# A change to a kernel

A Trainium2 kernel in Tile. Each change is traced through the code before it is run; then its result is given, and at the end why.

## The inputs

From the reference program:

~~~python
D_MODEL = 1024
BATCH = 1
SEQ = 256
DEPTH = 2
DEEPNORM_ALPHA = (2.0 * DEPTH) ** 0.25
DEEPNORM_BETA = (8.0 * DEPTH) ** -0.25
LN_EPS = 1e-5
N_ATTN_HEADS = 8
REL_BUCKETS = 32
REL_MAX_DIST = 2048
A_HEADS = 8
A_HEAD_DIM = D_MODEL // 16
A_WIDTH = A_HEADS * A_HEAD_DIM
A_PATTERNS = ((128, 1), (512, 4), (2048, 16))
A_BLOCK = 128
B_HEADS = 4
B_HEAD_DIM = D_MODEL // 8
B_WIDTH = B_HEADS * B_HEAD_DIM
B_CHUNK = 128
B_CONV = 4
AB_AQ = 0
AB_AK = AB_AQ + A_WIDTH
AB_AV = AB_AK + A_WIDTH
AB_BQ = AB_AV + A_WIDTH
AB_BK = AB_BQ + B_WIDTH
AB_BV = AB_BK + B_WIDTH
AB_BO = AB_BV + B_WIDTH
AB_BI = AB_BO + B_WIDTH
AB_BF = AB_BI + B_HEADS
AB_PROJ = AB_BF + B_HEADS
AB_MIX = A_WIDTH + B_WIDTH
C_HEADS = 8
C_GROUPS = 2
C_HPG = C_HEADS // C_GROUPS
C_HEAD_DIM = D_MODEL // 8
C_WIDTH = C_HEADS * C_HEAD_DIM
CMP_BLOCK = 32
CMP_STRIDE = 16
CMP_HIDDEN = 256
SLC_BLOCK = 64
SLC_TOP_N = 16
WIN = 512
C_QBLOCK = 64
C_OFF_KV = C_WIDTH
C_PROJ = C_OFF_GATE + 3 * C_HEADS
CHUNK = 64
def setup_inputs(seed=0):
    out = dict(first_inputs(seed))
    for name, value in second_inputs(seed + 1).items():
        if name != "x":
            out[name + "_2"] = value
    return out
def setup_inputs(seed=0):
    import zlib
    import numpy as np
    out = dict(_drawn_inputs(seed))
    spreads = {}
    factors = {'rel_bias': 4.0,
     'ab_head_norm': 6.595,
     'c_gate_b': 8.0,
     'c_cmp_pos': 3.538,
     'moe_br_g': 6.474,
     'moe_br_e': 8.0,
     'b_gate_2': 4.577,
     'gla_norm_g_2': 7.397,
     'sgu_ln_g_2': 7.342,
     'sgu_ln_b_2': 8.0,
     'sgu_b_2': 7.096}
    for name, (base, spread) in spreads.items():
        noise = np.random.default_rng([zlib.crc32(name.encode()), seed]).standard_normal(out[name].shape)
        drawn = base * np.exp(spread * noise) if base else spread * noise
        out[name] = jnp.asarray(drawn.astype(out[name].dtype))
    for name, factor in factors.items():
        out[name] = (out[name] * factor).astype(out[name].dtype)
    return out
~~~

## The kernel

This version passes the check below. Parts that the changes do not touch are left out, as marked.

~~~python
import math
from contextlib import ExitStack
import numpy as np
import concourse.bacc as _bacc
import concourse.bass as bass
import concourse.tile as _tile
from concourse import mybir
from concourse._compat import with_exitstack
from concourse.bass_utils import run_bass_kernel_spmd
F32 = mybir.dt.float32
F32R = mybir.dt.float32r
F16 = mybir.dt.float16
# ... lines 13 to 19 left out
PSUM = bass.MemoryType.PSUM
DRAM = bass.MemoryType.DRAM
P = 128
T = 256
D = 1024
KD = 8
# ... lines 26 to 29 left out
N_POOL = 19
POOL_U = ()
# ... lines 32 to 40 left out
def f32(ap):
    return ap.bitcast(F32)
def load_w(K, src, first=0):
    r = [None, None]
    for h in (first, 1 - first):
        r[h] = K.ring.tile([P, 2048], F32, name="w", tag="w")
        K.nc.sync.dma_start(r[h], src[:, h * 2048:(h + 1) * 2048])
    return r
def load_wk(K, src, first=0):
    return [w.rearrange("p (k c) -> p k c", k=4) for w in load_w(K, src, first)]
def split(K, srcs, shape, eng=None):
    eng = eng or K.nc.vector
    wh = K.spl.tile([P] + list(shape), F32R, name="wh", tag="wh")
    wl = K.spl.tile([P] + list(shape), F32R, name="wl", tag="wl")
    n = shape[0] // len(srcs)
    for i, src in enumerate(srcs):
        s = slice(i * n, (i + 1) * n)
        K.nc.scalar.copy(wh[:, s], src)
        eng.tensor_sub(wl[:, s], src, f32(wh[:, s]))
    return wh, wl
def proj_x(K, xh, xl, w, ncg, evac, engs="v"):
    nc = K.nc
    for cg in range(ncg):
        wh, wl = split(K, [v[:, :, cg * P:(cg + 1) * P] for v in w], [KD, P],
                       nc.gpsimd if engs[cg % len(engs)] == "g" else nc.vector)
        ps = K.ps.tile([P, T], F32, name="px", tag="ps")
        for k in range(KD):
            nc.tensor.matmul(ps, wh[:, k], xh[:, k], start=(k == 0), stop=False)
            nc.tensor.matmul(ps, wh[:, k], xl[:, k], start=False, stop=False)
        for k in range(KD):
            nc.tensor.matmul(ps, wl[:, k], xh[:, k], start=False, stop=(k == KD - 1))
        evac(cg, ps)
def mm_t(K, ps, xh, xl, w, n, order=(0, 2, 4, 6)):
    nc = K.nc
    for k0 in order:
        first, last = k0 == order[0], k0 == order[-1]
        wh, wl = split(K, [w[k0 // 4][:, k0 % 4:k0 % 4 + 2]], [2, n])
        for t in range(2):
            tt = slice(t * P, (t + 1) * P)
            for k in range(k0, k0 + 2):
                nc.tensor.matmul(ps[t], xh[:, k, tt], wh[:, k - k0], start=first and k == k0, stop=False)
                nc.tensor.matmul(ps[t], xl[:, k, tt], wh[:, k - k0], start=False, stop=False)
            for k in range(k0, k0 + 2):
                nc.tensor.matmul(ps[t], xh[:, k, tt], wl[:, k - k0], start=False,
                                 stop=last and k == k0 + 1)
def proj_t(K, xh, xl, w, n, evac):
    ps = [K.ps.tile([P, n], F32, name=f"pt{t}", tag="ps") for t in range(2)]
# ... lines 88 to 94 stand in the diff
    for t in range(2):
        tt = slice(t * P, (t + 1) * P)
        for i in range(len(ws)):
            ps = K.ps.tile([P, n], F32, name=f"pt{t}", tag="ps")
            for k in range(KD):
                wh, wl = (a[:, k % st] for a in sp[i][k // st])
                nc.tensor.matmul(ps, xh[:, k, tt], wh, start=(k == 0), stop=False)
# ... lines 102 to 110 stand in the diff
    for k in range(KD):
        nc.tensor.matmul(ps, wl[:, k], xh[:, k], start=False, stop=(k == KD - 1))
def out_proj(K, yh, yl, src, order=(0, 2, 4, 6)):
    nc = K.nc
    ps = []
    for n in range(2):
        w = load_wk(K, src[n], order[0] // 4)
        ps.append([K.ps.tile([P, 512], F32, name=f"po{n}{t}", tag="ps") for t in range(2)])
        if n == 0:
            mm_t(K, ps[n], yh, yl, w, 512, order)
            continue
        sp = [split(K, [w[k0 // 4][:, k0 % 4:k0 % 4 + 2]], [2, 512]) for k0 in order]
        for t in range(2):
            tt = slice(t * P, (t + 1) * P)
            for i, k0 in enumerate(order):
                for k in (k0, k0 + 1):
                    wh, wl = sp[i][0][:, k - k0], sp[i][1][:, k - k0]
                    nc.tensor.matmul(ps[n][t], yh[:, k, tt], wh, start=(k == order[0]), stop=False)
                    nc.tensor.matmul(ps[n][t], yl[:, k, tt], wh, start=False, stop=False)
                    nc.tensor.matmul(ps[n][t], yh[:, k, tt], wl, start=False, stop=(k == order[-1] + 1))
    return ps
def rstd_of(K, var, n, nm):
    r = K.small.tile([P, n], F32, name="rs" + nm, tag="rs" + nm)
    K.nc.vector.tensor_scalar_add(r, var, EPS)
    K.nc.gpsimd.tensor_tensor(r, r, K.mhalf[:, :n], OP.pow)
    return r
def ln_core(K, z, t, width=1024):
    nc = K.nc
    nb = width // 512
    st = K.small.tile([P, nb, 6], F32, name="bst", tag=f"bst{nb}")
    for b in range(nb):
        nc.vector.bn_stats(st[:, b], z[:, b * 512:(b + 1) * 512])
    mv = K.small.tile([P, 2], F32, name="bmv", tag="bmv")
    nc.vector.bn_aggr(mv, st)
    r = rstd_of(K, mv[:, 1:2], 1, "ln")
    nmr = K.small.tile([P, 1], F32, name="nmr", tag="nmr")
    nc.vector.scalar_tensor_tensor(nmr, mv[:, 0:1], -1.0, r, op0=OP.mult, op1=OP.mult)
    return r, nmr
def make_xt(K, h, x32=None):
    nc = K.nc
    xh = K.xt.tile([P, KD, T], F32R, name="xh", tag="xh")
    xl = K.xt.tile([P, KD, T], F32R, name="xl", tag="xl")
    for t in range(2):
        tt = slice(t * P, (t + 1) * P)
        for k in range(0, KD, 4):
            pool = K.pa if (k // 4 + t) % 2 else K.psu
            ps = pool.tile([P, 4, P], F32, name="pxt", tag="pa" if pool is K.pa else "psu")
            for j in range(4):
                nc.tensor.transpose(ps[:, j], h[:, t, (k + j) * P:(k + j + 1) * P], K.ident)
            nc.scalar.copy(xh[:, k:k + 4, tt], ps)
            nc.vector.tensor_sub(xl[:, k:k + 4, tt], ps, f32(xh[:, k:k + 4, tt]))
            if x32 is not None:
                nc.scalar.copy(x32[:, k:k + 4, tt], ps)
# ... lines 164 to 168 left out
def layer_norm(K, z, gi, need_xt=True, x32=None, both=False):
    nc = K.nc
    gb, bb = K.affine(gi)
    halves = [slice(0, 512), slice(512, 1024)]
    for t in range(2):
        if t and both:
            jk = K.spl.tile([P, D], F32, name="jk", tag="wh")
            mv = K.small.tile([P, 2], F32, name="lnm", tag="lnm")
            nc.scalar.activation(jk, z[:, t], AF.Copy, accum_out=mv[:, 0:1])
            nc.vector.tensor_scalar_mul(mv[:, 0:1], mv[:, 0:1], -1.0 / D)
            nc.scalar.activation(jk, z[:, t], AF.Square, bias=mv[:, 0:1], accum_out=mv[:, 1:2])
            r = K.small.tile([P, 2], F32, name="lnr", tag="lnr")
            nc.vector.tensor_scalar(r[:, 0:1], mv[:, 1:2], 1.0 / D, EPS, op0=OP.mult, op1=OP.add)
            nc.gpsimd.tensor_tensor(r[:, 0:1], r[:, 0:1], K.mhalf[:, :1], OP.pow)
            nc.vector.tensor_mul(r[:, 1:2], r[:, 0:1], mv[:, 0:1])
            for i, bs in enumerate(halves):
                nc.scalar.activation(z[:, t, bs], z[:, t, bs], AF.Identity, bias=r[:, 1:2], scale=r[:, 0:1])
                eng = nc.vector if i == 0 else nc.gpsimd
                eng.tensor_mul(z[:, t, bs], z[:, t, bs], gb[:, bs])
                eng.tensor_add(z[:, t, bs], z[:, t, bs], bb[:, bs])
            continue
        st = K.small.tile([P, 2, 6], F32, name="bst", tag="bst2")
        for b, bs in enumerate(halves):
            nc.vector.bn_stats(st[:, b], z[:, t, bs])
        mv = K.small.tile([P, 2], F32, name="bmv", tag="bmv")
        nc.vector.bn_aggr(mv, st)
        r = rstd_of(K, mv[:, 1:2], 1, "ln")
        nc.vector.scalar_tensor_tensor(z[:, t], z[:, t], mv[:, 0:1], gb, op0=OP.subtract, op1=OP.mult)
        for bs in halves:
            K.normed = nc.vector.scalar_tensor_tensor(z[:, t, bs], z[:, t, bs], r, bb[:, bs],
                                                      op0=OP.mult, op1=OP.add)
    return z, make_xt(K, z, x32) if need_xt else None
def mixer_ab(K, xh, xl, load_consts):
    nc = K.nc
    with ExitStack() as c:
        pool = c.enter_context(K.tc.tile_pool(name="mab", bufs=1))
        wk = c.enter_context(K.tc.tile_pool(name="mabw", bufs=2))
        wg = K.ring.tile([P, 2048], F32, name="w", tag="w").rearrange("p (k c) -> p k c", c=64)[:, 0:KD]
        nc.sync.dma_start(wg, K.A["ab_wg"])
# ... lines 208 to 211 left out
        wq = load_wk(K, K.A["ab_w"][3])
# ... lines 213 to 215 left out
        pg = K.ps.tile([64, T], F32, name="pg", tag="ps")
        proj_small(K, xh, xl, wg, 64, pg)
# ... lines 218 to 221 left out
        nc.scalar.activation(gi, pg[0:4], AF.Identity, bias=gbias[0:4])
        nc.scalar.activation(gf, pg[32:36], AF.Identity, bias=gbias[32:36])
# ... lines 224 to 226 left out
        nc.scalar.activation(e, e, AF.Ln, bias=1.0)
# ... lines 228 to 241 left out
        nc.scalar.activation(sc[:, 128:], M[:, 128:], AF.Exp, bias=m1, scale=-1.0)
# ... lines 243 to 245 left out
        for ch in range(2):
            s = slice(ch * P, (ch + 1) * P)
            pc = K.pa.tile([P, 12], F32, name="pc", tag="pa")
            nc.tensor.transpose(pc[:, 0:4], r[:, s], K.ident[0:4, 0:4])
            nc.tensor.transpose(pc[:, 4:8], em[:, s], K.ident[0:4, 0:4])
            if ch == 1:
                nc.tensor.transpose(pc[:, 8:12], sc[:, s], K.ident[0:4, 0:4])
# ... lines 253 to 256 left out
        def conv(c2, w):
            def evac(cg, ps):
# ... lines 259 to 261 left out
                nc.scalar.copy(xp[:, 3:], ps)
# ... lines 263 to 268 left out
            proj_x(K, xh, xl, w, 4, evac)
# ... lines 270 to 273 left out
        w = load_wk(K, K.A["ab_w"][0])
        proj_x(K, xh, xl, w, 4, lambda cg, ps: nc.scalar.mul(qT[:, cg], ps, 0.125))
        conv(1, load_wk(K, K.A["ab_w"][4]))
        nc.sync.dma_start(K.h, K.A["x"])
        bias = K.ring.tile([P, 2048], F32, name="w", tag="w").rearrange("p (h t) -> p h t", t=T)
        nc.sync.dma_start(bias, K.A["biasraw"])
        nc.vector.tensor_add(bias, bias, cab[:, 5 * P:].unsqueeze(1).to_broadcast([P, 8, T]))
        PT = mem[1][:, 0:1024].rearrange("p (c h t) -> p c h t", c=2, h=4)
        wkc = pool.tile([P, 4], F32, name="gwk")
        for h in range(4):
            pm = K.pa.tile([P, T], F32, name="pm", tag="pa")
            nc.tensor.matmul(pm, cab[0:4, (h + 1) * P:(h + 2) * P], M, start=True, stop=True)
            for ch in range(2):
                nc.vector.tensor_sub(PT[:, ch, h], cab[:, 0:P], pm[:, ch * P:(ch + 1) * P])
                nc.scalar.activation(PT[:, ch, h], PT[:, ch, h], AF.Exp, bias=cols[:, ch, h:h + 1])
# ... lines 289 to 293 left out
        w = load_wk(K, K.A["ab_w"][5])
        proj_t(K, xh, xl, w, 512,
               lambda t, ps: nc.scalar.copy(bv[:, t, :, 0:128], ps.rearrange("p (h v) -> p h v", h=4)))
        scale = 128.0 ** -0.5
        ktok = mem[1][:, 1024:1536].rearrange("p (h k) -> p h k", h=4)
        pk = K.pa.tile([P, 4, P], F32, name="pk", tag="pa")
        for h in range(4):
            nc.tensor.transpose(pk[:, h], bqk[:, 4 + h, 0:P], K.ident)
        nc.scalar.copy(ktok, pk)
        Cst = mem[0][:, 1040:1560].rearrange("p (h v) -> p h v", h=4)
        for h in range(4):
            vw = wk.tile([P, 130], F32, name="vw")
            nc.vector.tensor_scalar_mul(vw, bv[:, 0, h], wkc[:, h:h + 1])
            pC = K.pa.tile([P, 130], F32, name="pC", tag="pa")
            nc.tensor.matmul(pC, ktok[:, h], vw, start=True, stop=True)
            nc.scalar.copy(Cst[:, h], pC)
        qs = mem[1][:, 1536:2048].rearrange("p (h t) -> p h t", h=4)
        pq = K.pa.tile([P, 4, P], F32, name="pqs", tag="pa")
# ... lines 312 to 315 left out
        for ch in range(2):
            s = slice(ch * P, (ch + 1) * P)
            pS = K.pa.tile([P, 4, P], F32, name="pS", tag="pa")
# ... lines 319 to 346 left out
        w = load_wk(K, K.A["ab_w"][1])
        proj_x(K, xh, xl, w, 4, lambda cg, ps: nc.scalar.copy(kT[:, cg], ps))
        w = load_wk(K, K.A["ab_w"][2])
        proj_t(K, xh, xl, w, 512, lambda t, ps: nc.scalar.copy(av[:, t], ps))
        yh = K.yt.tile([P, KD, T], F32R, name="yh", tag="yh")
        yl = K.yt.tile([P, KD, T], F32R, name="yl", tag="yl")
        def attention(hpp):
            PTs = []
            for i in range(2):
# ... lines 356 to 358 left out
                for t in range(2):
                    nk = P * (t + 1)
                    tt = slice(t * P, (t + 1) * P)
                    ps = K.psu.tile([P, 2, nk], F32, name="pl", tag="psu")
# ... lines 363 to 366 left out
                    softmax_rows(K, wk, s, ps, bias[:, 4 * hpp + i:4 * hpp + i + 3:2, T - nk:], 2)
                    pt = K.pa.tile([P, 2, t + 1, P], F32, name="ptr", tag="pa")
                    for a in range(2):
                        for kt in range(t + 1):
                            nc.tensor.transpose(pt[:, a, kt], s[:, a, kt * P:(kt + 1) * P], K.ident)
                    nc.scalar.copy(PTa[:, :, 0:t + 1, tt], pt)
            for a in range(2):
                hp = 2 * hpp + a
                po = K.pa.tile([P, T], F32, name="po", tag="pa")
# ... lines 376 to 382 left out
                nc.scalar.copy(yh[:, hp], po)
                nc.vector.tensor_sub(yl[:, hp], po, f32(yh[:, hp]))
        def gated():
# ... lines 386 to 388 left out
            w = load_wk(K, K.A["ab_w"][6])
            proj_t(K, xh, xl, w, 512, lambda t, ps: nc.scalar.activation(bo[:, t], ps, AF.Sigmoid))
            for ch in range(2):
# ... lines 392 to 395 left out
                py = K.ps.tile([P, 4, P], F32, name="py", tag="ps")
                for h in range(4):
                    nc.tensor.transpose(py[:, h], hs[:, ch, h], K.ident)
                nc.scalar.copy(yh[:, 4:8, s], py)
# ... lines 400 to 403 left out
    return yh, yl
def softmax_rows(K, wk, s, ps, bias, n, gate=None):
    nc = K.nc
    nc.vector.tensor_add(s, ps, bias)
    nm = wk.tile([P, n], F32, name="nm", tag=f"nm{n}")
    sm = wk.tile([P, n], F32, name="sm", tag=f"sm{n}")
    nc.vector.tensor_reduce(nm, s, AX.X, OP.max, negate=True)
    for i in range(n):
        nc.scalar.activation(s[:, i], s[:, i], AF.Exp, bias=nm[:, i:i + 1], accum_out=sm[:, i:i + 1])
    nc.vector.reciprocal(sm, sm)
    if gate is not None:
        nc.vector.tensor_mul(sm, sm, gate)
    nc.vector.tensor_scalar_mul(s[:, 0], s[:, 0], sm[:, 0:1])
    for i in range(1, n):
        nc.scalar.mul(s[:, i], s[:, i], sm[:, i:i + 1])
def mixer_c(K, xh, xl):
    nc, A = K.nc, K.A
    with ExitStack() as c:
        pool = c.enter_context(K.tc.tile_pool(name="mc", bufs=1))
        wk = c.enter_context(K.tc.tile_pool(name="mcw", bufs=2))
        mem = [K.yt.tile([P, 2048], F32, name="mem" + n, tag=n) for n in ("yh", "yl")]
        def sm(shape, name, dt=F32):
            return pool.tile([P] + list(shape), dt, name=name)
        bias = sm([8, T], "biasc")
        nc.sync.dma_start(bias, A["biasraw"])
        mc = K.ring.tile([P, 2048], F32, name="w", tag="w")[:, 0:T]
        nc.sync.dma_start(mc, A["c_mc"])
        nc.vector.tensor_add(bias, bias, mc.unsqueeze(1).to_broadcast([P, 8, T]))
        cb = sm([2, 8, 16], "cb")
        nc.sync.dma_start(cb, A["c_cbias"])
        cm = sm([2, 2, 16], "cm")
        nc.sync.dma_start(cm, A["c_cmask"])
        for t in range(2):
            nc.vector.tensor_add(cb[:, t], cb[:, t], cm[:, 0, t].unsqueeze(1).to_broadcast([P, 8, 16]))
        pos = sm([2, 32], "pos")
        nc.sync.dma_start(pos, A["c_pos"])
        w2 = mem[0][:, 1536:2048].rearrange("p (a c n) -> p a c n", a=2, c=2)
        nc.sync.dma_start(w2, A["c_w2"])
        gb = pool.tile([24, 1], F32, name="gbc")
        nc.sync.dma_start(gb, A["c_gb"])
        wg = K.ring.tile([P, 2048], F32, name="w", tag="w")[:, 0:192].rearrange("p (k c) -> p k c", c=24)
        nc.sync.dma_start(wg, A["c_wg"])
# ... lines 446 to 462 stand in the diff
            proj_x(K, xh, xl, w, 4, lambda cg, ps: nc.scalar.mul(qT[:, 4 * b + cg], ps, P ** -0.5))
        for b in range(2):
            proj_x(K, xh, xl, wkv[b], 2, lambda cg, ps, b=b: nc.scalar.copy(kT[:, b, cg], ps))
        q_proj(0)
        cT = mem[0][:, 0:1024].rearrange("p (c t) -> p c t", c=4)
        w = load_wk(K, A["c_w"][2])
        proj_x(K, xh, xl, w, 4, lambda cg, ps: nc.scalar.copy(cT[:, cg], ps))
        hid = sm([2, 2, 32], "hid")
        kc = sm([32], "kc")
        vc = sm([2, P], "vc")
        for kd in range(2):
            tp = mem[1][:, kd * 1024:(kd + 1) * 1024].rearrange("p (c n) -> p c n", c=32)
            nc.vector.memset(tp[:, :, 30:32], 0.0)
            for o in range(2):
                nc.vector.tensor_add(
                    tp[:, 16 * o:16 * o + 16, 0:30].rearrange("p c (g n) -> p c g n", g=2),
                    cT[:, 2 * kd:2 * kd + 2, 16 * o:16 * o + 240].rearrange("p g (n c) -> p c g n", c=16),
                    pos[:, kd, 16 * o:16 * o + 16].unsqueeze(2).unsqueeze(3).to_broadcast([P, 16, 2, 15]))
            ph = K.ps.tile([P, T], F32, name="ph", tag="ps")
            for b in range(4):
                w1 = K.ring.tile([P, 2048], F32, name="w", tag="w")
                nc.sync.dma_start(w1, A["c_w1"][kd, b])
                w1 = w1.rearrange("p (c n) -> p c n", c=8)
                for j in range(8):
                    q = 32 * (j % 4)
                    nc.tensor.matmul(ph[q:q + 32], tp[:, 8 * b + j], w1[:, j],
                                     start=(b == 0 and j < 4), stop=(b == 3 and j >= 4))
            part = pool.tile([P, T], F32, name="part", tag="gT")
            nc.scalar.copy(part, ph)
            for cc in range(2):
                pq = K.ps.tile([P, 32], F32, name="pq", tag="ps")
                nc.tensor.matmul(pq, part[:, cc * P:(cc + 1) * P], K.c_qsum, start=True, stop=True)
                nc.scalar.activation(hid[:, kd, cc], pq, AF.Gelu_apprx_tanh)
        pk = K.ps.tile([P, 32], F32, name="pkc", tag="ps")
        for cc in range(2):
            nc.tensor.matmul(pk, w2[:, 0, cc], hid[:, 0, cc], start=(cc == 0), stop=(cc == 1))
        nc.scalar.copy(kc, pk)
        hr = mem[0][:, 1024:1536].rearrange("p (c g j n) -> p c g j n", c=2, g=2, j=4)
        nc.vector.memset(hr, 0.0)
        for cc in range(2):
            for j in range(4):
                nc.vector.tensor_copy(hr[:, cc, :, j, 0:15],
# ... lines 505 to 510 left out
        nc.scalar.copy(vc, pv)
        yh = K.yt.tile([P, KD, T], F32R, name="yh", tag="yh")
        yl = K.yt.tile([P, KD, T], F32R, name="yl", tag="yl")
        def scores(h):
            g = h // 4
            PTa = K.spl.tile([P, 2, 2, T], F32, name="PTa", tag="wh")
            for t in range(2):
                nk = P * (t + 1)
                tt = slice(t * P, (t + 1) * P)
                ps = K.psu.tile([P, 2, nk], F32, name="pl", tag="psu")
# ... lines 521 to 523 left out
                softmax_rows(K, wk, s, ps, bias[:, h, T - nk:].unsqueeze(1).to_broadcast([P, 2, nk]), 2,
                             gt[:, t, 8 + h:17 + h:8])
                pt = K.pa.tile([P, 2, t + 1, P], F32, name="ptr", tag="pa")
                for b in range(2):
                    for kt in range(t + 1):
                        nc.tensor.transpose(pt[:, b, kt], s[:, b, kt * P:(kt + 1) * P], K.ident)
                nc.scalar.copy(PTa[:, :, 0:t + 1, tt], pt)
            return PTa
        def mix(h, PTa):
# ... lines 533 to 540 left out
            nc.scalar.copy(yh[:, h], po)
            nc.vector.tensor_sub(yl[:, h], po, f32(yh[:, h]))
        pcT = sm([2, T], "pcT")
        def compressed(g):
            for t in range(2):
# ... lines 546 to 560 left out
                nc.vector.tensor_mul(mx, mx, gt[:, t, 4 * g:4 * g + 4])
                pc = wk.tile([P, 4, 32], F32, name="pc")
                nc.vector.memset(pc[:, :, 16:32], 0.0)
                nc.vector.tensor_mul(pc[:, :, 0:16], s, mx.unsqueeze(2).to_broadcast([P, 4, 16]))
                pt = K.pa.tile([P, P], F32, name="ptc", tag="pa")
                nc.tensor.transpose(pt, pc.rearrange("p h n -> p (h n)"), K.ident)
                nc.scalar.copy(pcT[:, g, tt], pt)
# ... lines 568 to 579 left out
def moe(K, l, xh, xl):
    nc, A, tc = K.nc, K.A, K.tc
    with ExitStack() as c:
# ... lines 583 to 591 left out
        def sm(shape, name, dt=F32):
            return mp.tile([P] + list(shape), dt, name=name)
# ... lines 594 to 598 left out
        wc = K.spl.tile([P, KD, 48], F32R, name="wc", tag="wh")
        nc.scalar.copy(wc[:, :, 0:24], wr)
        nc.gpsimd.tensor_sub(wc[:, :, 24:48], wr, f32(wc[:, :, 0:24]))
        lg = sm([2, 24], "lg")
        plg = K.ps.tile([P, 2, 48], F32, name="plg", tag="ps")
        for t in range(2):
            tt = slice(t * P, (t + 1) * P)
            for k in range(KD):
                nc.tensor.matmul(plg[:, t], xh[:, k, tt], wc[:, k], start=(k == 0), stop=False)
                nc.tensor.matmul(plg[:, t, 0:24], xl[:, k, tt], wc[:, k, 0:24], start=False, stop=(k == KD - 1))
        nc.vector.tensor_add(lg, plg[:, :, 0:24], br.unsqueeze(1).to_broadcast([P, 2, 24]))
        nc.vector.tensor_add(lg, lg, plg[:, :, 24:48])
        xth = [K.spl.tile([P, D], F32R, name="xth", tag="wh") for _ in range(2)]
        xtl = [K.spl.tile([P, D], F32R, name="xtl", tag="wl") for _ in range(2)]
        for t in range(2):
            nc.scalar.copy(xth[t], K.h[:, t])
# ... lines 615 to 627 left out
        for t in range(2):
            nc.scalar.activation(ge, lg[:, t, 0:4], AF.Exp, bias=ng[:, t:t + 1], accum_out=gs[:, t:t + 1])
# ... lines 630 to 704 left out
        def dispatch(s, g, tag="xh", tag_s="st"):
# ... lines 706 to 709 left out
            sel = K.spl.tile([P, 2, T], F32R, name="sel", tag="wh")
# ... lines 711 to 715 left out
            for k in range(0, KD, 2):
# ... lines 717 to 724 left out
                else:
                    nc.scalar.copy(xc[:, k:k + 2], ps)
            st = mw.tile([P, 2, T], F32R, name="st", tag=tag_s, bufs=2 if tag_s == "st" else 1)
            gs = mw.tile([P, 2, 2], F32, name="gs", tag="g" + tag_s)
            for t in range(2):
                sgs = K.spl.tile([P, 2, T], F32, name="sg", tag="wl")
# ... lines 731 to 734 left out
                ps = K.pa.tile([P, 2, P], F32, name="psg", tag="pa")
                for q in range(2):
                    nc.tensor.transpose(ps[:, q], sgs[:, 0, q * P:(q + 1) * P], K.ident)
# ... lines 738 to 741 left out
        def pair(of, i, load):
# ... lines 743 to 757 left out
            pt = K.pa.tile([P, 4, P], F32, name="pht", tag="pa")
            ht = mw.tile([P, 4, P], F32, name="ht", bufs=1)
            for i in range(2):
                c = slice(i * T, (i + 1) * T)
                nc.vector.tensor_mul(hh[:, c], gu[1][:, c], hh[:, c])
                for k in range(2 * i, 2 * i + 2):
                    nc.tensor.transpose(pt[:, k], hh[:, k * P:(k + 1) * P], K.ident)
                nc.scalar.copy(ht[:, 2 * i:2 * i + 2], pt[:, 2 * i:2 * i + 2])
            py = [K.ps.tile([P, 512], F32, name=f"py{n}", tag="ps") for n in range(2)]
# ... lines 767 to 775 left out
            yh = K.spl.tile([P, 2, 512], F32R, name="yh", tag="wh")
            yl = K.spl.tile([P, 2, 512], F32R, name="yl", tag="wl")
# ... lines 778 to 793 left out
        c1 = K.spl.tile([P, 8, 16], F32, name="c1", tag="wl")
        c2 = K.spl.tile([P, 8, 16], F32, name="c2", tag="wl")
# ... lines 796 to 818 left out
            for j in range(4):
                with ExitStack() as ic:
                    if j:
                        ic.enter_context(tc.If(rv > 2 * j))
                    if j == 2:
                        over = dispatch(so, 1, "xl")
                    def load(m, e, h, j=j):
                        wt = page()
                        u = 2 * j + e
                        nc.gpsimd.indirect_dma_start(
                            out=wt, out_offset=None, in_=A[m].rearrange("l e p (h c) -> (l e p h) c", h=2),
                            in_offset=bass.IndirectOffsetOnAxis(ap=rows[:, h, u:u + 1], axis=0))
                        return wt
                    pair(over, j % 2, load)
def mixer_g(K, l, xh, xl):
    nc, A = K.nc, K.A
    with ExitStack() as c:
        pool = c.enter_context(K.tc.tile_pool(name=f"mg{l}", bufs=1))
        wk = c.enter_context(K.tc.tile_pool(name=f"mgw{l}", bufs=2))
        yh = K.yt.tile([P, KD, T], F32R, name="yh", tag="yh")
        yl = K.yt.tile([P, KD, T], F32R, name="yl", tag="yl")
        def sm(shape, name, dt=F32, p=P):
            return pool.tile([p] + list(shape), dt, name=name)
        wgu = sm([T], "wgu", p=32)
        nc.sync.dma_start(wgu, A["g_wgu"][l])
        bg = sm([2], "bg")
        nc.sync.dma_start(bg, A["g_bg"][l])
        wa = K.ring.tile([P, 2048], F32, name="w", tag="w")[:, 0:256].rearrange("p (k c) -> p k c", c=32)
        nc.sync.dma_start(wa, A["g_wa"][l])
        gn = sm([P], "gn")
        nc.sync.dma_start(gn, A["g_gn"][l].to_broadcast([P, P]))
        sl = sm([2, 512], "sln")
        nc.sync.dma_start(sl[:, 0], A["g_sln"][l, 0:1].to_broadcast([P, 512]))
        nc.sync.dma_start(sl[:, 1], A["g_sln"][l, 1:2].to_broadcast([P, 512]))
        ws = sm([4, P], "ws")
        nc.sync.dma_start(ws, A["g_ws"][l])
        nc.vector.memset(ws[64:P, :, 0:64], 0.0)
        bs = sm([4], "bs")
        nc.sync.dma_start(bs, A["g_bs"][l])
        lm = sm([7, P], "lm", U8)
        lf = wk.tile([P, 7, P], F32, name="lf", bufs=1)
# ... lines 860 to 875 stand in the diff
        nc.scalar.activation(e, e, AF.Exp)
        nc.scalar.activation(e, e, AF.Ln, bias=1.0)
        nc.vector.tensor_scalar_min(xg, xg, 0.0)
        nc.vector.tensor_sub(xg, xg, e)
        b = e
        for j in range(2):
            nc.vector.tensor_tensor_scan(b[:, j], xg[:, j], xg[:, j], 0.0, op0=OP.add, op1=OP.bypass)
        qT = sm([2, T], "gqT")
        kT = sm([2, T], "gkT")
        w = load_wk(K, A["g_w"][l, 0])
        def evac(cg, ps):
            if cg < 2:
                nc.scalar.mul(qT[:, cg], ps, 0.125)
            else:
                nc.scalar.copy(kT[:, cg - 2], ps)
        proj_x(K, xh, xl, w, 4, evac)
        vg = sm([2, 512], "vg")
        w = load_wk(K, A["g_w"][l, 4])
        proj_t(K, xh, xl, w, 512, lambda t, ps: nc.scalar.activation(vg[:, t], ps, AF.Gelu))
        u = sm([2, 512], "gu")
        w = load_wk(K, A["g_w"][l, 3])
        proj_t(K, xh, xl, w, 512, lambda t, ps: nc.scalar.activation(u[:, t], ps, AF.Gelu))
        at = [sm([2, 2, P], f"at{i}") for i in range(2)]
        ao = [sm([2, P], f"ao{i}") for i in range(2)]
        qe = [sm([2, T], f"qe{i}") for i in range(2)]
        ke = [sm([2, T], f"ke{i}") for i in range(2)]
        for i in range(2):
            nc.vector.memset(qe[i], 0.0)
            nc.vector.memset(ke[i], 0.0)
        def scores(q, k, i):
            ps = K.pa.tile([P, 2, 2, P], F32, name="pga", tag="pa")
            r = slice(64 * i, 64 * i + 64)
            for t in range(2):
                for j in range(2):
                    tt = slice(t * P, (t + 1) * P)
                    nc.tensor.matmul(ps[:, t, j], k[r, j, tt], q[r, j, tt], start=True, stop=True)
            return ps
        for i in range(2):
            ps = scores(qT, kT, i)
            nc.vector.tensor_mul(at[i].rearrange("p t j c -> p (t j) c"), ps.rearrange("p t j c -> p (t j) c"),
                                 K.ident.unsqueeze(1).to_broadcast([P, 4, P]))
        for lv in range(8):
# ... lines 918 to 931 left out
            for i in range(2):
# ... lines 933 to 937 left out
                else:
                    ps = K.pa.tile([P, 2, P], F32, name="pgo", tag="pa")
# ... lines 940 to 943 left out
        for t in range(2):
            r, nmr = ln_core(K, vg[:, t], t, 512)
            nc.scalar.activation(vg[:, t], vg[:, t], AF.Identity, bias=nmr, scale=r)
            nc.vector.tensor_mul(vg[:, t], vg[:, t], sl[:, 0])
            nc.vector.tensor_add(vg[:, t], vg[:, t], sl[:, 1])
            ps = K.pa.tile([P, 4, P], F32, name="psv", tag="pa")
            for g in range(4):
                nc.tensor.matmul(ps[:, g], ws[:, g], vg[:, t, g * P:(g + 1) * P], start=True, stop=True)
# ... lines 952 to 956 left out
            py = K.pa.tile([P, 4, P], F32, name="py", tag="pa")
            for g in range(4):
                nc.tensor.transpose(py[:, g], u[:, t, g * P:(g + 1) * P], K.ident)
            nc.scalar.copy(yh[:, 4:8, tt], py)
            nc.vector.tensor_sub(yl[:, 4:8, tt], py, f32(yh[:, 4:8, tt]))
        on = sm([2, 4, P], "on")
        for t in range(2):
            po = K.pa.tile([P, 4, P], F32, name="pgov", tag="pa")
# ... lines 965 to 980 left out
        w = load_wk(K, A["g_w"][l, 2])
        proj_t(K, xh, xl, w, 512,
               lambda t, ps: nc.scalar.activation(sr[:, t].rearrange("p h v -> p (h v)"), ps, AF.Silu))
        for t in range(2):
            nc.vector.tensor_mul(sr[:, t], sr[:, t], on[:, t])
            tt = slice(t * P, (t + 1) * P)
            py = K.pa.tile([P, 4, P], F32, name="py", tag="pa")
            for h in range(4):
                nc.tensor.transpose(py[:, h], sr[:, t, h], K.ident)
            nc.scalar.copy(yh[:, 0:4, tt], py)
# ... lines 991 to 995 left out
TG = 16
NG = T // TG
# ... lines 998 to 1012 left out
def peer(K, l, xh, xl, x32, n_ahead):
    nc, A, tc = K.nc, K.A, K.tc
    NB = P // 2
    with ExitStack() as c:
        pa = c.enter_context(tc.tile_pool(name=f"pe{l}", bufs=1))
# ... lines 1018 to 1021 left out
        pick = pa.tile([P, 3, T], F32, name="pick")
        ids = pa.tile([P, NS], I32, name="ids")
        nc.gpsimd.iota(ids, pattern=[[P, NS]], base=l * P * P, channel_multiplier=1)
        top = pa.tile([P, 2, NS], F32, name="top")
        pos = pa.tile([P, NS], I32, name="pos")
        bad = pa.tile([1, 1], I32, name="bad")
        H = {}
        def u_phase(b):
# ... lines 1030 to 1033 left out
            for j in range(2):
# ... lines 1035 to 1038 left out
                else:
                    wh, wl = split(K, [w[:, j]], [KD, P], nc.gpsimd if b < N_POOL or b in POOL_U else nc.vector)
                    for k in range(KD):
                        nc.tensor.matmul(o, wh[:, k], xh[:, k], start=(k == 0), stop=False)
                        nc.tensor.matmul(o, wh[:, k], xl[:, k], start=False, stop=False)
                    for k in range(KD):
                        nc.tensor.matmul(o, wl[:, k], xh[:, k], start=False, stop=(k == KD - 1))
# ... lines 1046 to 1053 left out
        def gates(grp, mode, pc):
            t0, q0 = 8 * grp, 8 * grp % TG
            if q0 == 0:
                G["st"] = pc.tile([P, P, TG], F32, name="st")
            st = G["st"]
            o1 = K.spl.tile([P, 8, P], F32, name="o1", tag="wh")
            o2 = K.spl.tile([P, 8, P], F32, name="o2", tag="wl")
            if mode >= 2:
                nc.vector.tensor_tensor(o2, K.c_i128.unsqueeze(1).to_broadcast([P, 8, P]),
                                        pick[:, 1, t0:t0 + 8].unsqueeze(2).to_broadcast([P, 8, P]),
                                        OP.is_equal)
            for q in range(2):
                pool = K.ps if grp >= G_EARLY else K.pa
                ps = pool.tile([P, 4, P], F32, name="pG", tag="ps" if grp >= G_EARLY else "pa")
                for j in range(4 * q, 4 * q + 4):
                    i1, i2, g = (pick[:, n, t0 + j:t0 + j + 1] for n in range(3))
                    if mode < 2:
                        nc.gpsimd.tensor_scalar(o2[:, j], K.c_i128, i2, None, OP.is_equal)
                    if mode in (1, 2):
                        nc.vector.tensor_scalar(o1[:, j], K.c_i128, i1, g, op0=OP.is_equal, op1=OP.mult)
                    else:
                        nc.scalar.activation(o1[:, j], K.c_i128, AF.Abs, bias=i1, scale=-1.0)
                        nc.scalar.activation(o1[:, j], o1[:, j], AF.Relu, bias=g, scale=-2.0)
                    nc.tensor.matmul(ps[:, j % 4], o2[:, j], o1[:, j], start=True, stop=True)
                nc.scalar.copy(st[:, :, q0 + 4 * q:q0 + 4 * q + 4].rearrange("p i t -> p t i"), ps)
            if q0 + 8 == TG:
                nc.sync.dma_start(gd[t0 // TG], st.rearrange("p i t -> p (i t)"))
                t, tm = t0 // P, top[:, t0 // P]
                if t0 % P < TG:
                    nc.vector.tensor_reduce(tm, st[:, 0:NS], AX.X, OP.max)
                else:
                    gm = pc.tile([P, NS], F32, name="gm", bufs=1)
                    nc.vector.tensor_reduce(gm, st[:, 0:NS], AX.X, OP.max)
                    nc.vector.tensor_tensor(tm, tm, gm, OP.max)
        def sort(pc):
            mk = K.spl.tile([P, 4, NS], F32, name="smk", tag="wh")
# ... lines 1090 to 1096 left out
            cs = K.spl.tile([P, 4, NS], F32, name="scs", tag="wl")
            mf = mk.rearrange("p c n -> p (c n)")
            nc.vector.tensor_tensor_scan(cs.rearrange("p c n -> p (c n)"), mf, mf, 0.0, op0=OP.add, op1=OP.bypass)
            before = pc.tile([P, 4], F32, name="before", bufs=1)
# ... lines 1101 to 1104 left out
            pp = K.pa.tile([P, 2, 4], F32, name="ppn", tag="pa")
# ... lines 1106 to 1125 left out
        with tc.tile_pool(name=f"peb{l}", bufs=1) as pb, tc.tile_pool(name=f"pebw{l}", bufs=1) as pw, \
                tc.tile_pool(name=f"pec{l}", bufs=2) as pc:
            kT = pb.tile([P, 2, P], F32, name="kT")
            nc.sync.dma_start(kT, A["p_k"][l])
            wq = [load_wk(K, A["p_wq"][l, ch]) for ch in range(2)]
# ... lines 1131 to 1133 left out
            def score():
                qT, ps, cg, ch = waiting.pop()
                for t in range(2):
                    nc.tensor.matmul(ps[t][:, cg], qT[:, t * P:(t + 1) * P], kT[:, cg % 2],
                                     start=True, stop=True)
                    if cg == 3:
                        nc.scalar.copy(S[t][:, 4 * ch:4 * ch + 4], ps[t])
            for ch in range(4):
                ps = [K.pa.tile([P, 4, P], F32, name=f"pss{t}", tag="pa") for t in range(2)]
                def evac(cg, pq):
                    qT = pw.tile([P, T], F32, name="pqT", bufs=4)
                    nc.scalar.copy(qT, pq)
# ... lines 1146 to 1148 left out
                with K.tc.issue_after(K.normed.ins):
                    proj_x(K, xh, xl, wq[ch], 4, evac, WQ_ENGS[ch])
                if ch < 2:
                    wq.append(load_wk(K, A["p_wq"][l, ch + 2]))
# ... lines 1153 to 1156 left out
            I = pb.tile([P, 2, 2, 8, 16], U32, name="I")
# ... lines 1158 to 1164 left out
            for t in range(2):
# ... lines 1166 to 1184 left out
                g = pw.tile([P, 8, 16], F32, name="pg")
# ... lines 1186 to 1223 left out
                pp = K.pa.tile([P, 3, P], F32, name="ppk", tag="pa")
                for n, a in enumerate((i1, i2, g)):
                    nc.tensor.transpose(pp[:, n], a.rearrange("p h k -> p (h k)"), K.ident)
                nc.scalar.copy(pick[:, :, t * P:(t + 1) * P], pp)
                if t == 0:
                    for grp in range(G_EARLY):
                        gates(grp, 0, pc)
# ... lines 1231 to 1234 left out
            for grp in range(G_EARLY, T // 8):
                gates(grp, G_MODES[(grp - G_EARLY) % len(G_MODES)], pc)
# ... lines 1237 to 1244 left out
        with tc.tile_pool(name=f"peg{l}", bufs=2) as pg:
            for b in range(NB):
                if b % 4 == 0:
                    gt = pg.tile([P, NG, 8 * TG], F32, name="gt")
                    nc.sync.dma_start(gt, gd[:, :, b * 2 * TG:(b + 4) * 2 * TG].rearrange("g p c -> p g c"))
                a = H[b]
                o = (b % 4) * 2 * TG
                if b < NB - 1:
                    parts = [(a[:, :, h, 0:P].rearrange("p b (g t) -> p b g t", t=TG),
                              gt[:, h * NG // 2:(h + 1) * NG // 2, o:o + 2 * TG].rearrange("p g (b t) -> p b g t", b=2))
                             for h in range(2)]
                else:
                    parts = [(a[:, j, :, 0:P].rearrange("p h (g t) -> p h g t", t=TG),
                              gt[:, :, o + j * TG:o + j * TG + TG].rearrange("p (h g) t -> p h g t", h=2))
# ... lines 1259 to 1280 left out
            at = pv.tile([P, 2, 2 * HALF], F32, name="at", bufs=6)
# ... lines 1282 to 1291 left out
        def add(acc, a, w, tiles, first, last):
# ... lines 1293 to 1295 left out
            nc.scalar.copy(ah[:, 0:n], a)
            nc.vector.tensor_sub(al[:, 0:n], a, f32(ah[:, 0:n]))
            vh, vl = split(K, [w], [D])
# ... lines 1299 to 1315 left out
            return [[K.ps.tile([P, 512], F32, name=f"acc{t}{n}", tag="ps") for n in range(2)] for t in range(2)]
# ... lines 1317 to 1353 left out
def const_table():
# ... lines 1355 to 1358 left out
    c["ident"] = np.eye(P)
# ... lines 1360 to 1377 left out
def prepare(I):
    A = {}
# ... lines 1380 to 1389 left out
    wg = np.zeros((KD, P, 64), np.float32)
    wg[:, :, 0:4] = w[:, 3584:3588].reshape(KD, P, 4)
    wg[:, :, 32:36] = w[:, 3588:3592].reshape(KD, P, 4)
    A["ab_wg"] = np.ascontiguousarray(wg.transpose(1, 0, 2))
    gb = np.zeros((64, 1), np.float32)
    g = np32(I["ab_gate_b"])[0]
    gb[0:4, 0] = g[:4]
    gb[32:36, 0] = g[4:]
    A["ab_gb"] = gb
# ... lines 1399 to 1431 left out
        A[k] = np.ascontiguousarray(v.reshape(2, 16, kk, P, -1).transpose(0, 1, 3, 2, 4)).reshape(2, 16, P, 4096)
    w = np32(I["w_in_2"])
    cut = [(0, 512), (512, 1024), (1024, 1536), (1552, 2064), (2064, 2576)]
    A["g_w"] = np.stack([np.stack([lay_w(w[l][:, a:b])[0] for a, b in cut]) for l in range(2)])
    wa = np.zeros((2, P, KD, 32), np.float32)
    wa[:, :, :, 0:16] = w[:, :, 1536:1552].reshape(2, KD, P, 16).transpose(0, 2, 1, 3)
    A["g_wa"] = wa
    wgu = np.zeros((2, 32, T), np.float32)
    wgu[:, 0:16] = np32(I["w_gate_up_2"])
    A["g_wgu"] = wgu
# ... lines 1442 to 1463 left out
def tile_model(ctx, tc, A, out, stop=None, tap=None):
    nc = tc.nc
    K = Ctx()
    K.nc, K.tc, K.A = nc, tc, A
    cp = ctx.enter_context(tc.tile_pool(name="const", bufs=1))
    K.small = ctx.enter_context(tc.tile_pool(name="small", bufs=2))
    K.hp = ctx.enter_context(tc.tile_pool(name="hp", bufs=1))
    K.xt = ctx.enter_context(tc.tile_pool(name="xt", bufs=1))
    K.spl = ctx.enter_context(tc.tile_pool(name="spl", bufs=4))
    first = ctx.enter_context(ExitStack())
    K.ring = first.enter_context(tc.tile_pool(name="ring0", bufs=RING))
    K.ps = ctx.enter_context(tc.tile_pool(name="ps", bufs=4, space=PSUM))
    K.pa = ctx.enter_context(tc.tile_pool(name="pa", bufs=2, space=PSUM))
    K.psu = ctx.enter_context(tc.tile_pool(name="psu", bufs=2, space=PSUM))
    K.h = K.hp.tile([P, 2, D], F32, name="h", tag="h")
# ... lines 1479 to 1486 left out
    K.ident = K.c_ident
    to = cp.tile([P, 2, P], BF16, name="to")
    K.tri, K.one = to[:, 0], to[:, 1]
    K.mhalf = cp.tile([P, 4], F32, name="mhalf")
    nc.vector.memset(K.mhalf, -0.5)
    def affine(i):
        gb = K.ring.tile([P, 2048], F32, name="w", tag="w").rearrange("p (a d) -> p a d", d=D)
        nc.sync.dma_start(gb[:, 0], A["affR"][i, 0:1].to_broadcast([P, D]))
        nc.sync.dma_start(gb[:, 1], A["affR"][i, 1:2].to_broadcast([P, D]))
        return gb[:, 0], gb[:, 1]
    K.affine = affine
    xh = K.xt.tile([P, KD, T], F32R, name="xh", tag="xh")
    xl = K.xt.tile([P, KD, T], F32R, name="xl", tag="xl")
    for k in range(0, KD, 2):
        nc.scalar.copy(xh[:, k:k + 2], xin[:, k:k + 2])
# ... lines 1502 to 1511 left out
            return True
        return False
    with tc.tile_pool(name="yt0", bufs=1) as K.yt:
        def consts():
            nc.sync.dma_start(cst, A["consts"])
            w = K.ring.tile([P, 2048], F32, name="w", tag="w")[:, 0:T]
            nc.sync.dma_start(w, A["c_to"])
            nc.gpsimd.tensor_copy(to.rearrange("p a b -> p (a b)"), w)
        yh, yl = mixer_ab(K, xh, xl, consts)
        ps = out_proj(K, yh, yl, A["ab_wo"], (4, 6, 0, 2))
        resid(ps)
    K.h, (xh, xl) = layer_norm(K, K.h, 0)
    if done("h0a"):
        return
    moe(K, 0, xh, xl)
    K.h, (xh, xl) = layer_norm(K, K.h, 1, both=True)
    if done("h0b"):
        return
    with tc.tile_pool(name="yt1", bufs=1) as K.yt:
        yh, yl = mixer_c(K, xh, xl)
        ps = out_proj(K, yh, yl, A["c_wo"])
        resid(ps)
    K.h, (xh, xl) = layer_norm(K, K.h, 2)
    if done("h1a"):
        return
    moe(K, 1, xh, xl)
    first.close()
    K.ring = ctx.enter_context(tc.tile_pool(name="ring", bufs=7))
    K.h, _ = layer_norm(K, K.h, 3, need_xt=False, both=True)
    if done("h1b"):
        return
    K.h, (xh, xl) = layer_norm(K, K.h, 4, both=True)
    if done("hin"):
        return
    for l in range(2):
        with tc.tile_pool(name=f"yg{l}", bufs=1) as K.yt:
            yh, yl = mixer_g(K, l, xh, xl)
            ps = out_proj(K, yh, yl, A["g_wo"][l], (4, 6, 0, 2))
            resid(ps)
        with tc.tile_pool(name=f"x32{l}", bufs=1) as xp:
            x32 = xp.tile([P, KD, T], F32, name="x32f")
            K.h, (xh, xl) = layer_norm(K, K.h, 5 + 2 * l, x32=x32)
# ... lines 1554 to 1560 stand in the diff
            return
    for t in range(2):
        for bs in (slice(0, 512), slice(512, 1024)):
            nc.sync.dma_start(out[:, t, bs], K.h[:, t, bs])
def build(nc, A, stop=None):
    aps = {n: nc.dram_tensor(n, a.shape, mybir.dt.from_np(a.dtype), kind="ExternalInput").ap()
           for n, a in A.items()}
    out = nc.dram_tensor("out", (P, 2, D), F32, kind="ExternalOutput").ap()
    with _tile.TileContext(nc) as tc:
        tile_model(tc, aps, out, stop)
def kernel(**I):
    A = prepare(I)
    nc = _bacc.Bacc("TRN2", target_bir_lowering=False, num_devices=1)
    build(nc, A)
    r = run_bass_kernel_spmd(nc, [A], core_ids=[0])
    o = np.asarray(r.results[0]["out"])
    return np.ascontiguousarray(o.transpose(1, 0, 2)).reshape(1, T, D)
~~~

## The check

Each version is built for the chip and then run in the instruction-level simulator with its race detector on. The run must end, and the outputs must be finite and agree with the reference within bounds. A version can fail by a data race, a semaphore race, a deadlock, NaN or inf, wrong values, a read of memory that it has not written, or a refusal by the build. The simulator fills memory that was never written with NaN and refuses most reads of bytes that still belong to an earlier tile. Tile gives a tile its slot at its first write; tiles of one tag take their slots in the order in which the code first writes them, while other ready work may be reordered; a deadlock over slots is found when the kernel is built.

## Change 1, to the kernel above

~~~diff
--- before.py
+++ after.py
@@ -88,7 +88,7 @@
     mm_t(K, ps, xh, xl, w, n)
     for t in range(2):
         evac(t, ps[t])
-def proj_tiles(K, xh, xl, ws, n, evac):
+def proj_tiles(K, xh, xl, ws, n, evac, between):
     nc = K.nc
     st = 1024 // n
     sp = [[split(K, [w[k0 // 4][:, k0 % 4:k0 % 4 + st]], [st, n]) for k0 in range(0, KD, st)] for w in ws]
@@ -102,9 +102,16 @@
                 nc.tensor.matmul(ps, xl[:, k, tt], wh, start=False, stop=False)
                 nc.tensor.matmul(ps, xh[:, k, tt], wl, start=False, stop=(k == KD - 1))
             evac(i, t, ps)
-def proj_small(K, xh, xl, w, n, ps):
+        if t == 0:
+            between()
+def proj_small(K, xh, xl, w, n, ps, pool=None):
     nc = K.nc
-    wh, wl = split(K, [w], [KD, n])
+    if pool is None:
+        wh, wl = split(K, [w], [KD, n])
+    else:
+        wh, wl = (pool.tile([P, KD, n], F32R, name=m) for m in ("nwh", "nwl"))
+        nc.scalar.copy(wh, w)
+        nc.gpsimd.tensor_sub(wl, w, f32(wh))
     for k in range(KD):
         nc.tensor.matmul(ps, wh[:, k], xh[:, k], start=(k == 0), stop=False)
         nc.tensor.matmul(ps, wh[:, k], xl[:, k], start=False, stop=False)
@@ -446,17 +453,18 @@
         kT = sm([2, 2, T], "kT")
         v = sm([2, 2, T], "v")
         wkv = [load_wk(K, A["c_w"][3 + b]) for b in range(2)]
+        gt = sm([2, 24], "gt")
+        def gates():
+            pg = K.ps.tile([24, T], F32, name="pgc", tag="ps")
+            proj_small(K, xh, xl, wg, 24, pg, pool)
+            gT = pool.tile([P, T], F32, name="gT", tag="gT")[0:24]
+            nc.scalar.activation(gT, pg, AF.Sigmoid, bias=gb)
+            pgt = K.pa.tile([P, 2, 24], F32, name="pgt", tag="pa")
+            for t in range(2):
+                nc.tensor.transpose(pgt[:, t], gT[:, t * P:(t + 1) * P], K.ident[0:24, 0:24])
+            nc.scalar.copy(gt, pgt)
         proj_tiles(K, xh, xl, [[u[:, :, 256:] for u in w] for w in wkv], 256,
-                   lambda b, t, ps: nc.scalar.copy(v[:, t, b], ps))
-        gt = sm([2, 24], "gt")
-        pg = K.ps.tile([24, T], F32, name="pgc", tag="ps")
-        proj_small(K, xh, xl, wg, 24, pg)
-        gT = pool.tile([P, T], F32, name="gT", tag="gT")[0:24]
-        nc.scalar.activation(gT, pg, AF.Sigmoid, bias=gb)
-        pgt = K.pa.tile([P, 2, 24], F32, name="pgt", tag="pa")
-        for t in range(2):
-            nc.tensor.transpose(pgt[:, t], gT[:, t * P:(t + 1) * P], K.ident[0:24, 0:24])
-        nc.scalar.copy(gt, pgt)
+                   lambda b, t, ps: nc.scalar.copy(v[:, t, b], ps), gates)
         qT = sm([8, T], "qT")
         def q_proj(b):
             w = load_wk(K, A["c_w"][b])
@@ -860,16 +868,17 @@
         nc.sync.dma_start(lf, A["g_lm"])
         nc.vector.tensor_copy(lm, lf)
         v = sm([2, 512], "gv")
-        proj_tiles(K, xh, xl, [load_wk(K, A["g_w"][l, 1])], 512, lambda i, t, ps: nc.scalar.copy(v[:, t], ps))
-        pa = K.ps.tile([32, T], F32, name="pa", tag="ps")
-        proj_small(K, xh, xl, wa, 32, pa)
-        aT = sm([T], "aT", p=32)
-        nc.scalar.copy(aT, pa)
         xg = sm([2, T], "xg")
-        for j in range(2):
-            pl = K.ps.tile([P, T], F32, name="plg", tag="ps")
-            nc.tensor.matmul(pl, wgu[:, j * P:(j + 1) * P], aT, start=True, stop=True)
-            nc.scalar.activation(xg[:, j], pl, AF.Identity, bias=bg[:, j:j + 1])
+        def decays():
+            pa = K.ps.tile([32, T], F32, name="pa", tag="ps")
+            proj_small(K, xh, xl, wa, 32, pa, pool)
+            aT = sm([T], "aT", p=32)
+            nc.scalar.copy(aT, pa)
+            for j in range(2):
+                pl = K.ps.tile([P, T], F32, name="plg", tag="ps")
+                nc.tensor.matmul(pl, wgu[:, j * P:(j + 1) * P], aT, start=True, stop=True)
+                nc.scalar.activation(xg[:, j], pl, AF.Identity, bias=bg[:, j:j + 1])
+        proj_tiles(K, xh, xl, [load_wk(K, A["g_w"][l, 1])], 512, lambda i, t, ps: nc.scalar.copy(v[:, t], ps), decays)
         e = sm([2, T], "eg")
         nc.vector.tensor_scalar_mul(e, xg, -1.0)
         nc.vector.tensor_tensor(e, e, xg, OP.min)
@@ -1554,7 +1563,7 @@
             if done(f"g{l}a"):
                 return
             peer(K, l, xh, xl, x32, N_AHEAD)
-        K.h, xs = layer_norm(K, K.h, 6 + 2 * l, need_xt=(l == 0), both=True)
+        K.h, xs = layer_norm(K, K.h, 6 + 2 * l, need_xt=(l == 0), both=False)
         if l == 0:
             xh, xl = xs
         if done(f"g{l}b"):
~~~

### Trace

1. The hunks, in order.
 - `proj_tiles` gains a required parameter `between`.
 - `proj_tiles` calls `between()` once, after the t=0 passes. `proj_small` gains `pool=None`; with a pool it takes tiles `nwh`/`nwl` `[P, KD, n]` F32R there, copies on ScalarE and subtracts on GpSimd, instead of taking `wh`/`wl` from `K.spl`.
 - `mixer_c`: `gt` is allocated earlier, and the gate code becomes `gates()`, run between the t=0 and t=1 passes (PSUM tags "ps" and "pa", SBUF tag "gT").
 - `mixer_g`: `xg` is allocated earlier, and the decay code becomes `decays()`, run the same way (three "ps" tiles, plus `aT`).
 - Final `layer_norm(6+2l)`: `both=True` becomes `both=False`.

2. Call sites. `between` has no default, so a caller passing six arguments would stop the build. The two printed calls pass `gates` and `decays`. `mixer_ab` uses `proj_t` and `proj_small(K, xh, xl, wg, 64, pg)`; the latter gets `pool=None` and the old split. Unprinted lines are marked as untouched, and no other call is printed.

3. Trips through `proj_tiles`. In `mixer_c`, n=256, so st=4 and k0 takes 0 and 4: two splits for each of two weights, four pairs in all. `K.spl` has `bufs=4`, so tags "wh" and "wl" are both full, and every pair is read again at t=1.
 Does `between()` ask for a fifth pair while t=1 still needs the four? A fifth would wait for a release that comes only after t=1's matmuls; those first write `pt1`, which in tag "ps" follows `pgc`, and the matmuls that first write `pgc` would need the fifth pair. The new branch draws `wh, wl = (pool.tile([P, KD, n], F32R, name=m) for m in ("nwh", "nwl"))`, so no "wh" or "wl" slot is requested. `gates` takes nothing else from `K.spl`.
 In `mixer_g`, n=512, st=2 and k0 runs 0, 2, 4, 6: again four pairs, and `decays` takes none. That cycle cannot form.

4. PSUM slots. Tag "ps" has four slots, tag "pa" two. In `mixer_c` the first writes run pt0 (i=0), pt0 (i=1), `pgc`, pt1 (i=0), pt1 (i=1). Each pt tile is evacuated by `evac(i, t, ps)` right after its last matmul. `pgc` is read by the Sigmoid, and `pgt` by the copy into `gt`. The fifth allocation reuses the first slot, whose reader is the copy into `v[:, 0, 0]`; that copy depends only on earlier PE work.
 In `mixer_g` the sequence is pt0, `pa`, `pl` (j=0), `pl` (j=1), pt1. The fifth takes pt0's slot, freed by the copy into `v[:, 0]`. Each tile has its own bank, so an interleaved group's `start` cannot clear another group's written-bits.

5. Could engine queues wait in a circle? In the code, the PE order is t=0 matmuls, the small projection, the transposes (or the 32-row matmuls), then t=1. The transposes wait for the Sigmoid of `pg`, which waits for earlier matmuls and the load of `gb`. In `decays`, the `wgu` matmul waits for the copy into `aT`, which waits for `pa`. On ScalarE, the copy into `nwh` needs only the loaded `wg` or `wa`, and GpSimd's subtraction needs only that copy. Every arrow points backward in program order. Semaphores for all of these come from Tile's recorded tile accesses.

6. Who writes what before it is read?
 - `wg` is a ring slot loaded by `nc.sync.dma_start(wg, A["c_wg"])` before `wkv` is loaded. Its readers now precede those of the old order, and the next printed ring request, in `q_proj`, still follows them. The same holds for `wa` against later `load_wk` calls.
 - `gb` is loaded earlier; `wgu` and `bg` are loaded at the head of `mixer_g`.
 - `gt[:, t]` is written for both t by `nc.scalar.copy(gt, pgt)`, since the transposes fill all 2×24 columns.
 - `xg[:, 0]` and `xg[:, 1]` are written in `decays`, which runs inside the call that precedes `nc.vector.tensor_scalar_mul(e, xg, -1.0)`.
 - `nwh` and `nwl` are fully written over `[P, 8, n]` before k=0 reads them.

7. Names. `gates` closes over `pool`, `wg`, `gb`, `gt`, `xh` and `xl`, none rebound before the call. Inside `proj_small`, `pool` is the parameter. `gT`, `pg`, `pa`, `pl` and `aT` become locals; no printed line after the calls reads them under those names. `part` takes tag "gT" later, and its single slot is released after the two transposes, as in the old order.

8. Operand rules. `nc.gpsimd.tensor_sub(wl, w, f32(wh))` has all operands in SBUF, so GpSimd's lack of a PSUM port, a rule of the Trainium skill's page "PSUM — Partial Sum Buffer", does not bind. Shapes match: `wg` is 192 = 8×24 and `wa` is 256 = 8×32. The F32R output through GpSimd has the same form as `moe`'s `wc[:, :, 24:48]`. The high/low arithmetic keeps its values, since both forms subtract the rounded copy from the source.

9. Space. `nwh` and `nwl` add 2×8×24×4 = 1536 bytes per partition in `mixer_c` and 2×8×32×4 = 2048 in `mixer_g`. `RING` and parts of the pools are left out, so the total cannot be formed; the growth is small.

10. `both=False` in the last layer norm. At t=1 the branch `if t and both` is skipped and the `bn_stats` path runs, as it already does at t=0. It takes "bst2", "bmv" and "rsln" from `K.small`, with two slots each; every earlier holder is read and done within its own t. All of `z[:, 1]` is rewritten by `scalar_tensor_tensor` with `gb`, then by halves with `r` and `bb`, and `make_xt` or the output DMA follows.
 Mean, variance and eps are the same mathematics as the accumulator route: (z−mean)·g·rstd+b.
 Does `K.normed` go stale? It is now set at t=1 by this call too, but `peer` uses it after `layer_norm(5 + 2 * l, x32=x32)`, which sets it afresh. No trouble arises there.

11. Weighing. The riskiest new access is the small projection issued while all four `wh`/`wl` pairs are still held for t=1; the `pool.tile` branch closes it by using separate memory. Left over are a build refusal for space that cannot be summed and an unseen caller of `proj_tiles`. No printed line leads to a race, stale bytes or changed values, so the forecast is that the version passes.

Verdict before the run: it passes the check (chance of passing: 89 in 100).

### Result

The version passed the check.

## Why change 1 passed

A near version deadlocked:

~~~text
DeadlockException: Deadlock detected!
Tile pc_4615 (needed by I-4616, InstMemset from kernel.py::566) is waiting for a slot of tag 'pc' (without tag= or offset=, a tile's tag is its name) of pool 'mcw' (bufs=2); all of that tag's slots are held by pc_4345, pc_4367.
Tile wh_3721 (needed by I-3723, InstTensorCopy from kernel.py::58) is waiting for a slot of tag 'wh' (without tag= or offset=, a tile's tag is its name) of pool 'spl' (bufs=4); all of that tag's slots are held by wh_3652, wh_3656, wh_3660, wh_3664.
[cut]
~~~

From that version to this one:

~~~diff
--- before.py
+++ after.py
@@ -105,7 +105,12 @@
         if t == 0:
             between()
-def proj_small(K, xh, xl, w, n, ps):
+def proj_small(K, xh, xl, w, n, ps, pool=None):
     nc = K.nc
-    wh, wl = split(K, [w], [KD, n])
+    if pool is None:
+        wh, wl = split(K, [w], [KD, n])
+    else:
+        wh, wl = (pool.tile([P, KD, n], F32R, name=m) for m in ("nwh", "nwl"))
+        nc.scalar.copy(wh, w)
+        nc.gpsimd.tensor_sub(wl, w, f32(wh))
     for k in range(KD):
         nc.tensor.matmul(ps, wh[:, k], xh[:, k], start=(k == 0), stop=False)
@@ -452,5 +457,5 @@
         def gates():
             pg = K.ps.tile([24, T], F32, name="pgc", tag="ps")
-            proj_small(K, xh, xl, wg, 24, pg)
+            proj_small(K, xh, xl, wg, 24, pg, pool)
             gT = pool.tile([P, T], F32, name="gT", tag="gT")[0:24]
             nc.scalar.activation(gT, pg, AF.Sigmoid, bias=gb)
@@ -867,5 +872,5 @@
         def decays():
             pa = K.ps.tile([32, T], F32, name="pa", tag="ps")
-            proj_small(K, xh, xl, wa, 32, pa)
+            proj_small(K, xh, xl, wa, 32, pa, pool)
             aT = sm([T], "aT", p=32)
             nc.scalar.copy(aT, pa)
~~~

The place most easily broken is the small projection that `between()` starts after the t=0 passes of `proj_tiles`. By then `sp` holds four `wh`/`wl` pairs: in `mixer_c` two weights times k0 = 0 and 4, in `mixer_g` k0 = 0, 2, 4, 6. `K.spl` has `bufs=4`, so both tags are full, and the t=1 matmuls, written after `between()`, still read every pair.

The near version called `split` there and asked for a fifth pair. Its message shows this: `wh_3721`, needed by a copy, waits for tag 'wh' of pool 'spl' (bufs=4), held by `wh_3652`, `wh_3656`, `wh_3660`, `wh_3664`. Those four are likely the `wh` tiles of the pairs in `sp`. Their release depends on t=1 matmuls, whose `pt1` tiles come after `pgc` (in `mixer_g`, after `pa`) in the first-write order of tag "ps", and that tile is first written by the small projection's matmuls, which need the fifth pair. The 'pc' line names a later tile of the same mixer and is likely a consequence.

In this version `wh, wl = (pool.tile([P, KD, n], F32R, name=m) for m in ("nwh", "nwl"))` takes the pair from the mixer's own pool, under names that no printed line uses elsewhere, so no 'wh' slot is requested. The deciding rule, that a tile waits for a slot of its tag until a holder is released, is in the message; the counts are in the code.

On a chip. No chip run of this version is shown, and a pass in the simulator leaves that open.

The trace in hindsight. The forecast was right. Step 3 decided it: four pairs against `bufs=4`, and the branch that avoids a fifth. The near version's message confirms the cycle that step predicted.



Step 2 relied on unprinted lines containing no other caller of `proj_tiles`, and step 9 left the space total open because `RING` and parts of the pools are not printed. The pass settles both for the build, and in the simulator it bears out step 10, which found no trouble in `both=False`.

To carry over. When code is moved between two uses of tiles that stay live, count the slots of each tag already held at that point, and, where all of a tag's slots are held, check that the moved code takes its own tiles from another tag or pool.
